# A change to a kernel

A Trainium2 kernel in Tile for eight cores. Each change is traced through the code before it is run; then its result is given, and at the end why.

## The inputs

From the reference program:

~~~python
D_MODEL = 1024
BATCH = 1
SEQ = 1024
DEPTH = 1
N_META = 16
BLOCK = 128
PAD_FRONT = BLOCK - N_META
WINDOW = 128
A_HEADS = 4
A_QK_DIM = 64
A_V_DIM = 2 * A_QK_DIM
A_WIDTH = A_HEADS * A_V_DIM
B_HEADS = 8
B_KV_HEADS = 2
B_GROUP = B_HEADS // B_KV_HEADS
B_HEAD_DIM = 64
B_WIDTH = B_HEADS * B_HEAD_DIM
B_KV_WIDTH = B_KV_HEADS * B_HEAD_DIM
N_BUCKETS = 32
MAX_DISTANCE = 128
N_BIAS_HEADS = A_HEADS + B_HEADS
EPS = 1e-6
NEG = -1e30
COLS = [A_HEADS * 2 * A_QK_DIM, A_HEADS * 2 * A_QK_DIM, A_WIDTH, A_WIDTH,
        B_WIDTH, B_KV_WIDTH, B_KV_WIDTH, B_WIDTH, D_MODEL, D_MODEL]
SPLITS = [int(v) for v in np.cumsum(COLS)[:-1]]
D_IN = int(sum(COLS))
kernel_name = "hybrid_diffattn_swa_gated_encoder"
_drawn_inputs = setup_float32
def setup_float32(seed: int = 0) -> dict:
    key = jax.random.key(0)
    ks = jax.random.split(key, 20)
    f32 = jnp.float32
    nrm = lambda k, shape, s: jax.random.normal(k, shape, f32) * s
    return {
        "x": nrm(ks[0], (BATCH, SEQ, D_MODEL), 1.0),
        "meta_tokens": nrm(ks[1], (N_META, D_MODEL), 1.0),
        "rel_bias": nrm(ks[2], (N_BUCKETS, N_BIAS_HEADS), 0.5),
        "pre_norm_g": 1.0 + nrm(ks[3], (DEPTH, D_MODEL), 0.01),
        "w_in": nrm(ks[4], (DEPTH, D_MODEL, D_IN), D_MODEL ** -0.5),
        "b_in": nrm(ks[5], (DEPTH, D_IN), 0.01),
        "lambda_q1": nrm(ks[6], (DEPTH, A_QK_DIM), 0.1),
        "lambda_k1": nrm(ks[7], (DEPTH, A_QK_DIM), 0.1),
        "lambda_q2": nrm(ks[8], (DEPTH, A_QK_DIM), 0.1),
        "lambda_k2": nrm(ks[9], (DEPTH, A_QK_DIM), 0.1),
        "subln_g": 1.0 + nrm(ks[10], (DEPTH, A_V_DIM), 0.01),
        "sink": nrm(ks[11], (DEPTH, B_HEADS), 0.5),
        "w_out_a": nrm(ks[12], (DEPTH, A_WIDTH, D_MODEL), A_WIDTH ** -0.5),
        "w_out_b": nrm(ks[13], (DEPTH, B_WIDTH, D_MODEL), B_WIDTH ** -0.5),
        "w_out": nrm(ks[14], (DEPTH, D_MODEL, D_MODEL), D_MODEL ** -0.5),
        "post_norm_g": 1.0 + nrm(ks[15], (DEPTH, D_MODEL), 0.01),
    }
def setup_float32(seed=0):
    import zlib
    import numpy as np
    out = dict(_drawn_inputs(seed))
    spreads = {}
    factors = {'pre_norm_g': 3.955,
     'lambda_q1': 2.953,
     'lambda_k2': 8.0,
     'subln_g': 42.779,
     'sink': 64.0,
     'post_norm_g': 46.146,
     'b_in': 4.591}
    for name, (base, spread) in spreads.items():
        noise = np.random.default_rng([zlib.crc32(name.encode()), seed]).standard_normal(out[name].shape)
        drawn = base * np.exp(spread * noise) if base else spread * noise
        out[name] = __import__('jax').numpy.asarray(drawn.astype(out[name].dtype))
    for name, factor in factors.items():
        out[name] = (out[name] * factor).astype(out[name].dtype)
    return out
def setup_inputs():
    return {k: jnp.asarray(v).astype(jnp.bfloat16) for k, v in setup_float32(0).items()}
~~~

## The kernel

This version passes the check below. Parts that the changes do not touch are left out, as marked.

~~~python
import numpy as np
import ml_dtypes
import concourse.bass as bass
import concourse.tile as tile
from concourse import mybir
from concourse.libnrt import get_dma_mask_from_physical, logical_to_physical_core_id, PhysicalAddress
from concourse.kernels.custom_comms.operand import DstId, remote_transfer
AF = mybir.ActivationFunctionType
OP = mybir.AluOpType
BF = mybir.dt.bfloat16
F32 = mybir.dt.float32
EPS = 1e-6
BIG = 1e30
M0 = 1040
MA = 2064
# ... lines 16 to 22 left out
def _selectors():
    sel = np.zeros((2, 53, 28 + 384), np.float32)
    for s in range(2):
# ... lines 26 to 28 left out
        for c, r in enumerate(rows):
            sel[s, r, c] = 1.0
        for i, r in enumerate([8 + 2 * s, 9 + 2 * s, 52]):
            sel[s, r, 28 + 128 * i:28 + 128 * (i + 1)] = 1.0
    return sel
C_QA, C_KA, C_ZA, C_QB, C_ZB, C_G, C_KB, C_PRE, C_SUB = 0, 2, 4, 6, 8, 10, 18, 19, 27
def kernel(tc, ins, outs):
    nc = tc.nc
    x = ins["x"][0]
    w_in = ins["w_in"][0]
    b_in = ins["b_in"]
    out = outs[0][0]
    POOL = [mybir.EngineType.Pool]
    V, S, G, T, sy = nc.vector, nc.scalar, nc.gpsimd, nc.tensor, nc.sync
    BFN = ml_dtypes.bfloat16
# ... lines 44 to 49 left out
    msk[0, 0, :112] = BIG
    msk[3, 1, :] = BIG
    msk[:, 0, :] -= 0.0
    msk = np.where(msk > 0, BIG, -BIG)
    c_msk = nc.inline_tensor(msk.reshape(4, 256).astype(BFN), name="c_msk")
    c_sel = nc.inline_tensor(_selectors().reshape(106, 412).astype(BFN), name="c_sel")
    scrA = nc.dram_tensor("scrA", [4, MA], BF)
    scrS = nc.dram_tensor("scrS", [8, 1024], BF)
    with (
        tc.sbuf_pool(name="per", bufs=1) as per,
# ... lines 60 to 65 stand in the diff
        def big(shape, dt):
            t_ = wk.tile([128, 2080], F32, name="big", tag="big")
            n = int(np.prod(shape[1:]))
            v = t_[0:shape[0], 0:n] if dt == F32 else t_[0:shape[0], :].bitcast(dt)[:, 0:n]
            if len(shape) == 3:
                v = v.rearrange("p (a b) -> p a b", a=shape[1])
            return v
        def pm(shape, dt=F32):
            return psM.tile(shape, dt, name="m", tag="m")
        def psum2():
            return psS.tile([128, 2, 512], F32, name="s", tag="s")
        kall = P("kall", [128, 4, 2, 256])
        vall = P("vall", [128, 4, 2, 256])
        kvprev = P("kvprev", [128, 200])
        kvnext = P("kvnext", [128, 200])
        ogr = [[P(f"ogr{t}{ab}", [128, 2, 128]) for ab in range(2)] for t in range(2)]
        mixr = [P(f"mixr{t}", [128, 4, 128]) for t in range(2)]
        orc = [P(f"orc{t}", [128, 3, 1024]) for t in range(2)]
        idj = P("idj", [128, 384])
        xt = P("xt", [128, 2, 1024])
        xm = P("xm", [16, 1024])
        oh = P("oh", [32, 512])
        relb = P("relb", [32, 12])
# ... lines 89 to 104 stand in the diff
        wv3 = w_in.rearrange("(k p) c -> p k c", p=128)
        gated = []
        def gate(*tiles):
            for g_ in tiles:
                V.memset(g_[0:1, 0, 0:1], 0.0)
        def wtile(name, n):
            return P(name, [128, 8, n])
        def wload(t, segs):
            o = 0
            for off, w in segs:
# ... lines 115 to 191 stand in the diff
            + [y[:] for y in mixr] + [o[:] for o in orc],
            sems=13,
        ) as cc:
            semK, semV, semB = cc.sems[0:3]
            semO = [cc.sems[3:5], cc.sems[5:7]]
            semM = cc.sems[7:9]
            semF = [cc.sems[9:11], cc.sems[11:13]]
            def send(plan, after=None):
                for arm in tc.SwitchCoreId(POOL, n=256):
                    lg = arm.logical
# ... lines 202 to 204 left out
                    for (dr, dst, src, sem, n) in plan(r):
                        pd = logical_to_physical_core_id(lg - r + dr, arm.node_id_4, trn_type="TRN2")
                        items.append((get_dma_mask_from_physical(psrc, pd), pd, dst, src, sem, n))
                    items.sort(key=lambda it: bin(it[0]).count("1"))
                    taken = 0
                    tr = []
                    for (mask, pd, dst, src, sem, n) in items:
# ... lines 212 to 218 left out
                        tr.append(remote_transfer(dst_ids=[DstId(rid=pa.rid, pnc=pa.pnc)], dma_engine_mask=m,
                                                  remote_sem=sem.sem, src=src, dst=dst))
                    if tr:
                        cc.remote_dma_fused(tr)
                    if after:
                        after(r)
            wqb = wtile("wqb", 256)
            wza, wzb = wtile("wza", 256), wtile("wzb", 256)
            wgb, wga = wtile("wgb", 512), wtile("wga", 512)
            E = P("E", [128, 2, 1168])
            EB = P("EB", [128, 2, 4, 384])
            woa, wob = P("woa", [128, 4, 512]), P("wob", [128, 4, 512])
            wo = P("wo", [128, 8, 1024])
            mk = P("mk", [128, 2, 128])
# ... lines 233 to 245 stand in the diff
                                                           [[1, 128], [1024, 4], [1, 384]]))
            def load_woab(t, src):
                v = src.rearrange("(k p) c -> p k c", p=128)
                for i, off in enumerate([s * 2, 2 - s * 2]):
                    sy.dma_start(out=t[:, 2 * i:2 * i + 2, :], in_=v[:, bass.ds(off, 2), bass.ds(s * 512, 512)])
            def load_wo(i):
                wov = ins["w_out"][0].rearrange("(k p) c -> p k c", p=128)
                sy.dma_start(out=wo[:, 4 * i:4 * i + 4, :], in_=wov[:, bass.ds(s * 4 if i == 0 else 4 - s * 4, 4), :])
            def load_gpost():
                sy.dma_start(out=gpost[:], in_=ins["post_norm_g"][:, :].partition_broadcast(128))
            def wload_h(t, off, h):
                sy.dma_start(out=t[:, :, h * 256:(h + 1) * 256], in_=wv3[:, :, bass.ds(off + h * 256, 256)])
            grp = lambda r: [4 * (r // 4) + i for i in range(4)]
            def proj(w, h, n, m0=128):
                ps = pm([128, 512])
                for k in range(8):
# ... lines 262 to 269 stand in the diff
                S.activation(out=kas[:, h, :], in_=ps[:, 0:256], func=AF.Identity, bias=c)
                for m in range(2):
                    V.tensor_scalar(out=kbd[m * 64:(m + 1) * 64, h, m * 16:(m + 1) * 16],
                                    in0=ps[m * 64:(m + 1) * 64, 256:272],
                                    scalar1=c[m * 64:(m + 1) * 64, :], scalar2=None, op0=OP.add)
            send(lambda r: [(d, kall[:, r % 4], kas[:], semK, 4) for d in grp(r)])
            cc.wait_inc(semK, 16, acquire=[kall[:]])
# ... lines 277 to 284 stand in the diff
                c0 = [0, 128, 144][t]
                ps = pm([128, 512])
                for k in range(8):
                    T.matmul(ps[:, 0:320], lhsT=hnT[:, k, c0:c0 + 128], rhs=wv[:, k, :], start=(k == 0), stop=(k == 7))
                V.tensor_tensor(out=vas[:, t, :] if t < 2 else vam[:], in0=ps[:, 0:256], in1=vbias[:, 0:256], op=OP.add)
                V.tensor_tensor(out=kvb[:, t, 128:192], in0=ps[:, 256:320], in1=vbias[:, 256:320], op=OP.add)
                if t == 0:
                    gate(wza)
                    wload(wza, [(s * 256 + 1536, 256)])
            send(lambda r: [(d, vall[:, r % 4], vas[:], semV, 4) for d in grp(r)])
            cc.wait_inc(semV, 16, acquire=[vall[:]])
            V.memset(EB[0:1, 0, 0, 0:1], 0.0)
            load_eb()
            qaT = P("qaT", [128, 2, 256])
            qbT = P("qbT", [128, 2, 256])
            def qproj(w, dst, h, cb):
                ps = proj(w, h, 256)
                V.tensor_scalar(out=dst[:, h, :].rearrange("p (t q) -> p t q", t=2),
                                in0=ps[:, 0:256].rearrange("p (t q) -> p t q", t=2)[:, :, ::-1],
                                scalar1=cols[:, cb + h:cb + h + 1], scalar2=-0.125, op0=OP.add, op1=OP.mult)
            for h in range(2):
                qproj(wqa, qaT, h, C_QA)
            ps = proj(wkb, 0, 272)
            ckb = cols[:, C_KB:C_KB + 1]
            S.activation(out=kvb[:, 0:2, 0:128], in_=ps[:, 0:256].rearrange("p (t q) -> p t q", t=2), func=AF.Identity, bias=ckb)
            S.activation(out=kvb[:, 2, 112:128], in_=ps[:, 256:272], func=AF.Identity, bias=ckb)
            def nbr(r):
                b, jj = 4 * (r // 4), r % 4
                lo = (b + jj - 1, kvnext[:], kvb[:, 0, :], semB, 8) if jj else (r, kvprev[:], kvb[:, 2, :], semB, 8)
                hi = (b + jj + 1, kvprev[:], kvb[:, 1, :], semB, 8) if jj < 3 else (r, kvnext[:], kvb[:, 0, :], semB, 8)
                return [lo, hi]
            send(nbr)
# ... lines 317 to 338 stand in the diff
                ps = proj(w, h, 256)
                th = wk.tile([128, 256], BF, name="th")
                S.activation(out=th[:], in_=ps[:, 0:256], func=AF.Tanh, bias=hcols[:, cb:cb + 1], scale=0.5)
                zb = wk.tile([128, 256], BF, name="zb")
                S.activation(out=zb[:], in_=ps[:, 0:256], func=AF.Identity, bias=cols[:, cb:cb + 1])
                V.scalar_tensor_tensor(out=zs[:, i, :], in0=th[:], scalar=1.0, in1=zb[:], op0=OP.add, op1=OP.mult)
            thg = P("thg", [128, 8, 256])
# ... lines 346 to 381 stand in the diff
                    V.tensor_tensor(out=rl[:, 1:2], in0=rl[:, 1:2], in1=neglam[:], op=OP.mult)
                    u.D = wk.tile([128, 2, 128], BF, name="D")
                    for m in range(2):
                        V.tensor_scalar(out=u.D[:, m, :], in0=J, scalar1=rl[:, m:m + 1], scalar2=None, op0=OP.mult)
                    u.aT = wk.tile([128, 9, 128], BF, name="aT", tag="pT")
                def tr(u, g):
                    pt = pm([128, 3, 128])
                    for b in range(3):
                        blk = 3 * g + b
                        for m in range(2):
# ... lines 392 to 398 stand in the diff
                    u.op = pm([128, 128])
                    for blk in range(9):
# ... lines 401 to 416 stand in the diff
                    T.transpose(pt[:], u.on[:], ID)
                    V.scalar_tensor_tensor(out=ogs[t][0][:, h, :], in0=pt[:], scalar=gsub[:],
                                           in1=zs[:, h, t * 128:(t + 1) * 128], op0=OP.mult, op1=OP.mult)
                    if h == 1:
                        og_send(t, 0)
# ... lines 422 to 447 stand in the diff
                        S.activation(out=u.PB[:, h, :], in_=u.ssb[:, h, :], func=AF.Exp, bias=u.mn[:, h:h + 1], scale=-1.0)
                def d(u):
                    pass
                def tr(u, g):
                    if g == 2:
                        return
                    pt = pm([128, 2, 3, 128], BF)
# ... lines 455 to 464 stand in the diff
                    vb = [kvprev[:, 128:193], kvb[:, 0, 128:193], kvb[:, 1, 128:193]] if t == 0 else \
                         [kvb[:, 0, 128:193], kvb[:, 1, 128:193], kvnext[:, 128:193]]
                    for h in range(4):
                        for b in range(3):
                            T.matmul(u.op[:, h, :], lhsT=u.pT[:, h, b, :], rhs=vb[b], start=(b == 0), stop=(b == 2))
# ... lines 470 to 476 stand in the diff
                    V.tensor_tensor(out=u.on[:], in0=u.op[:, :, 0:64], in1=rl[:].unsqueeze(2).broadcast_to([128, 4, 64]), op=OP.mult)
                def f2(u):
                    t = u.t
                    pt = pm([128, 2, 128], BF)
                    for pr in range(2):
                        T.transpose(pt[:, pr, :], u.on[:, 2 * pr:2 * pr + 2, :].rearrange("p h d -> p (h d)"), ID)
                    V.tensor_tensor(out=ogs[t][1][:], in0=pt[:], in1=zs[:, 2:4, t * 128:(t + 1) * 128], op=OP.mult)
                    og_send(t, 1)
            def og_send(t, ab):
# ... lines 486 to 488 left out
            def yhalf(t, ab):
                w = wob if ab else woa
                ps = pm([128, 4, 128])
                first = True
                for src, ko in ((ogs[t][ab], 0), (ogr[t][ab], 2)):
                    for c in range(4):
                        for k in range(2):
                            T.matmul(ps[:, c, :], lhsT=w[:, ko + k, c * 128:(c + 1) * 128], rhs=src[:, k, :],
                                     start=first, stop=(ko == 2 and k == 1 and c == 3), skip_group_check=True)
                            first = False
                m_ = wk.tile([128, 4, 128], BF, name=f"mx{ab}")
                for c in range(0, 4, 2):
                    V.scalar_tensor_tensor(out=m_[:, c:c + 2], in0=thg[:, 4 * ab + c:4 * ab + c + 2, t * 128:(t + 1) * 128],
                                           scalar=1.0, in1=ps[:, c:c + 2], op0=OP.add, op1=OP.mult)
                    if (t, 1 - ab) in mxs:
                        if c == 0:
                            mxs[t] = P(f"mix{t}", [128, 4, 128])
                        V.tensor_tensor(out=mxs[t][:, c:c + 2], in0=m_[:, c:c + 2], in1=mxs[t, 1 - ab][:, c:c + 2], op=OP.add)
# ... lines 507 to 511 left out
            def wo_mm(t, half):
                if half == 0:
                    ys[t] = psum2()
                src = mixr[t] if half else mxs[t]
                for n in range(2):
                    for k in range(4):
                        T.matmul(ys[t][:, n, :], lhsT=src[:, k, :], rhs=wo[:, 4 * half + k, n * 512:(n + 1) * 512],
                                 start=(half == 0 and k == 0), stop=(half == 1 and k == 3), skip_group_check=True)
            def final(t):
                zg = big([128, 2, 512], F32)
                junk = wk.tile([128, 512], BF, name="junkF")
                ss = wk.tile([128, 2], F32, name="ssF")
                for n in range(2):
                    S.activation(out=junk[:], in_=ys[t][:, n, :], func=AF.Square, scale=0.5 / 32.0, accum_out=ss[:, n:n + 1])
                    V.scalar_tensor_tensor(out=zg[:, n, :], in0=ys[t][:, n, :], scalar=0.5, in1=gpost[:, n * 512:(n + 1) * 512],
                                           op0=OP.mult, op1=OP.mult)
                ms = wk.tile([128, 1], F32, name="msF")
                V.scalar_tensor_tensor(out=ms[:], in0=ss[:, 0:1], scalar=EPS, in1=ss[:, 1:2], op0=OP.add, op1=OP.add)
                rs = wk.tile([128, 1], F32, name="rsF")
                G.tensor_tensor(out=rs[:], in0=ms[:], in1=mhalf[:, 0:1], op=OP.pow)
                fo = P(f"fo{t}", [128, 1024])
                ov = out.rearrange("(j t p) f -> t p j f", j=4, t=2)
                for n in range(2):
                    cs = slice(n * 512, (n + 1) * 512)
                    V.scalar_tensor_tensor(out=fo[:, cs], in0=zg[:, n, :], scalar=rs[:], in1=xt[:, t, cs], op0=OP.mult, op1=OP.add)
# ... lines 537 to 540 left out
                with tc.If(pid == 0):
                    for n in range(2):
                        cs = slice(n * 512, (n + 1) * 512)
                        sy.dma_start(out=ov[t, :, 0, cs], in_=fo[:, cs])
                        sy.dma_start(out=ov[t, :, 1:4, cs], in_=orc[t][:, :, cs])
            A = {(t, h): UnitA(t, h) for t in range(2) for h in range(2)}
            B = [UnitB(t) for t in range(2)]
            units = [A[0, 0], A[0, 1], B[0], A[1, 0], A[1, 1], B[1], None]
            q = lambda h: (lambda: qproj(wqb, qbT, h, C_QB))
# ... lines 550 to 558 stand in the diff
                        gate(wgb[:, :, h * 256:])
                        wload_h(wgb, s * 512 + 4352, h)
                elif i == 1:
                    for h in range(2):
                        gate(wga[:, :, h * 256:])
                        wload_h(wga, s * 512 + 3328, h)
                elif i == 2:
                    gate(woa)
                    load_woab(woa, ins["w_out_a"][0])
                    load_woab(wob, ins["w_out_b"][0])
                elif i == 3:
                    gate(wo)
                    load_wo(0)
                    load_gpost()
# ... lines 573 to 604 stand in the diff
            final(0)
            yhalf(1, 1)
            mix_send(1)
            wo_mm(1, 0)
            wo_mm(1, 1)
            final(1)
~~~

## The check

Each version is built for the chip and then run in the instruction-level simulator with its race detector on. The run must end, and the outputs must be finite and agree with the reference within bounds. A version can fail by a data race, a semaphore race, a deadlock, NaN or inf, wrong values, a read of memory that it has not written, or a refusal by the build. The simulator fills memory that was never written with NaN and refuses most reads of bytes that still belong to an earlier tile. Tile gives a tile its slot at its first write; tiles of one tag take their slots in the order in which the code first writes them, while other ready work may be reordered; a deadlock over slots is found when the kernel is built.

## Change 1, to the kernel above

~~~diff
--- before.py
+++ after.py
@@ -60,6 +60,7 @@
         tc.sbuf_pool(name="wk", bufs=2) as wk,
         tc.psum_pool(name="ps", bufs=2) as psS,
         tc.psum_pool(name="pm", bufs=4) as psM,
+        tc.manual_schedule(),
     ):
         def P(name, shape, dt=BF, tag=None):
             return per.tile(shape, dt, name=name, tag=tag or name)
@@ -89,16 +90,29 @@
         brow = P("brow", [53, 128])
         for t in range(2):
             S.dma_start(out=xt[:, t, :], in_=x[t * 128:(t + 1) * 128, :])
+        S.dma_start(out=xm[:], in_=ins["meta_tokens"][:, :])
+        S.dma_start(out=brow[0:42, :], in_=b_in.rearrange("o (r p) -> (o r) p", p=128))
+        S.dma_start(out=brow[42:50, :], in_=ins["pre_norm_g"].rearrange("o (r p) -> (o r) p", p=128))
+        S.dma_start(out=brow[50:51, :], in_=ins["subln_g"][:, :])
         S.dma_start(out=idj[:], in_=c_idj[:, :])
-        S.dma_start(out=xm[:], in_=ins["meta_tokens"][:, :])
         ID = idj[:, 0:128]
         J = idj[:, 128:256]
         J2 = idj[:, 256:384]
         G.dma_start(out=relb[:], in_=ins["rel_bias"][:, :])
         G.dma_start(out=oh[:], in_=c_oh[:, :])
-        G.dma_start(out=brow[42:50, :], in_=ins["pre_norm_g"].rearrange("o (r p) -> (o r) p", p=128))
-        G.dma_start(out=brow[0:42, :], in_=b_in.rearrange("o (r p) -> (o r) p", p=128))
-        G.dma_start(out=brow[50:51, :], in_=ins["subln_g"][:, :])
+        hnT = P("hnT", [128, 8, 272])
+        mhalf = P("mhalf", [128, 2], F32)
+        G.memset(mhalf[:], -0.5)
+        LA = P("LA", [12, MA])
+        LB = P("LB", [12, 1024])
+        G.memset(LB[:], BIG)
+        kbd = P("kbd", [128, 2, 32])
+        G.memset(kbd[:], 0.0)
+        kvb = P("kvb", [128, 3, 200])
+        G.memset(kvb[:], 2.0)
+        Pp = [P(f"P{i}", [128, 2, 1152]) for i in range(2)]
+        for p_ in Pp:
+            G.memset(p_[:, :, 0:112], 0.0)
         pid = sy.partition_id()
         s = sy.snap(pid // 4)
         j = sy.snap(pid % 4)
@@ -115,77 +129,108 @@
                 sy.dma_start(out=t[:, :, o:o + w], in_=wv3[:, :, bass.ds(off, w)])
                 o += w
         bflat = b_in[0]
-        wka = wtile("wka", 256)
-        wload(wka, [(s * 256 + 512, 256)])
         sel = P("sel", [53, 412])
         sy.dma_start(out=sel[:], in_=c_sel[bass.ds(s * 53, 53), :])
         sy.dma_start(out=brow[51:53, :].rearrange("r (a p) -> r a p", a=2),
                      in_=bass.AP(b_in, bflat[bass.ds(s * 64 + 2560, 64)].offset, [[128, 2], [0, 2], [1, 64]]))
+        wka = wtile("wka", 256)
+        wload(wka, [(s * 256 + 512, 256)])
         wv = wtile("wv", 320)
         wload(wv, [(s * 256 + 1024, 256), (s * 64 + 2688, 64)])
         wqa = wtile("wqa", 256)
         wload(wqa, [(s * 256, 256)])
         wkb = wtile("wkb", 128)
         wload(wkb, [(s * 64 + 2560, 64), (s * 64 + 2560, 64)])
-        lps = pm([128, 512])
-        T.matmul(lps[0:12, :], lhsT=relb[:, :], rhs=oh[:, :], start=True, stop=True)
-        lin = P("lin", [12, 512])
-        V.tensor_copy(out=lin[:], in_=lps[0:12, :])
-        LA = P("LA", [12, MA])
-        LB = P("LB", [12, 1024])
-        c_lo = M0 - 256
-        G.memset(LB[:], BIG)
-        V.tensor_copy(out=LA[:, 0:c_lo], in_=lin[:, 0:1].broadcast_to([12, c_lo]))
-        V.tensor_copy(out=LA[:, c_lo:c_lo + 512], in_=lin[:])
-        V.tensor_copy(out=LA[:, c_lo + 512:MA], in_=lin[:, 511:512].broadcast_to([12, MA - c_lo - 512]))
-        V.tensor_copy(out=LB[:, 384:641], in_=lin[:, 128:385])
-        G.dma_start(out=scrA[:, :], in_=LA[0:4, :])
-        G.dma_start(out=scrS[:, :], in_=LB[4:12, :])
-        hnT = P("hnT", [128, 8, 272])
-        mhalf = P("mhalf", [128, 2], F32)
-        G.memset(mhalf[:], -0.5)
-        cols_ps = pm([128, 28])
-        T.matmul(cols_ps[:], lhsT=brow[:], rhs=sel[:, 0:28], start=True, stop=True)
+        def bias_lines():
+            lps = pm([128, 512])
+            T.matmul(lps[0:12, :], lhsT=relb[:, :], rhs=oh[:, :], start=True, stop=True)
+            lin = P("lin", [12, 512])
+            S.copy(out=lin[:], in_=lps[0:12, :])
+            c_lo = M0 - 256
+            S.copy(out=LA[:, 0:c_lo], in_=lin[:, 0:1].broadcast_to([12, c_lo]))
+            S.copy(out=LA[:, c_lo:c_lo + 512], in_=lin[:])
+            S.copy(out=LA[:, c_lo + 512:MA], in_=lin[:, 511:512].broadcast_to([12, MA - c_lo - 512]))
+            S.copy(out=LB[:, 384:641], in_=lin[:, 128:385])
+            G.dma_start(out=scrA[:, :], in_=LA[0:4, :])
+            G.dma_start(out=scrS[:, :], in_=LB[4:12, :])
         cols = P("cols", [128, 28], F32)
-        V.tensor_copy(out=cols[:], in_=cols_ps[:])
         hcols = P("hcols", [128, 28], F32)
-        V.tensor_scalar(out=hcols[:], in0=cols_ps[:], scalar1=0.5, scalar2=None, op0=OP.mult)
         gpre = P("gpre", [128, 8])
-        V.tensor_copy(out=gpre[:], in_=cols_ps[:, C_PRE:C_PRE + 8])
         gsub = P("gsub", [128, 1], F32)
-        V.tensor_scalar(out=gsub[:], in0=cols_ps[:, C_SUB:C_SUB + 1], scalar1=0.4, scalar2=None, op0=OP.mult)
         vbias = P("vbias", [128, 320])
-        vb_ps = pm([128, 384])
-        for i in range(3):
-            T.matmul(vb_ps[:, 128 * i:128 * (i + 1)], lhsT=sel[:, 28 + 128 * i:28 + 128 * (i + 1)], rhs=brow[:], start=True, stop=True)
+        def columns():
+            cols_ps = pm([128, 28])
+            T.matmul(cols_ps[:], lhsT=brow[:], rhs=sel[:, 0:28], start=True, stop=True)
+            vb_ps = pm([128, 384])
+            for i in range(3):
+                T.matmul(vb_ps[:, 128 * i:128 * (i + 1)], lhsT=sel[:, 28 + 128 * i:28 + 128 * (i + 1)], rhs=brow[:],
+                         start=True, stop=True)
+            V.tensor_copy(out=gpre[:], in_=cols_ps[:, C_PRE:C_PRE + 8])
+            V.tensor_copy(out=cols[:], in_=cols_ps[:])
+            V.tensor_scalar(out=hcols[:], in0=cols_ps[:], scalar1=0.5, scalar2=None, op0=OP.mult)
+            V.tensor_scalar(out=gsub[:], in0=cols_ps[:, C_SUB:C_SUB + 1], scalar1=0.4, scalar2=None, op0=OP.mult)
+            return vb_ps
+        class Norm:
+            def __init__(u, src, ntok, col0):
+                u.src, u.n, u.col0 = src, ntok, col0
+            def stat(u, on_dve=False):
+                n, src = u.n, u.src
+                bg = wk.tile([128, 1024], BF, name="junk", tag="pT")
+                u.ss = wk.tile([128, 1], F32, name="ss")
+                if on_dve:
+                    V.tensor_tensor_reduce(out=bg[0:n, :], in0=src[0:n, :], in1=src[0:n, :], scale=1.0, scalar=0.0,
+                                           op0=OP.mult, op1=OP.add, accum_out=u.ss[0:n, :])
+                else:
+                    S.activation(out=bg[0:n, :], in_=src[0:n, :], func=AF.Square, accum_out=u.ss[0:n, :])
+            def rstd(u):
+                n = u.n
+                ms = wk.tile([128, 1], F32, name="ms", bufs=3)
+                V.tensor_scalar(out=ms[0:n, :], in0=u.ss[0:n, :], scalar1=1.0 / 1024, scalar2=EPS, op0=OP.mult, op1=OP.add)
+                u.rs = wk.tile([128, 1], F32, name="rs", bufs=3)
+                G.tensor_tensor(out=u.rs[0:n, :], in0=ms[0:n, :], in1=mhalf[0:n, 0:1], op=OP.pow)
+            def diag(u):
+                n = u.n
+                rh = wk.tile([128, 1], BF, name="rh")
+                V.tensor_copy(out=rh[0:n, :], in_=u.rs[0:n, :])
+                rl = wk.tile([128, 1], F32, name="rl0")
+                V.tensor_tensor(out=rl[0:n, :], in0=u.rs[0:n, :], in1=rh[0:n, :], op=OP.subtract)
+                u.D = wk.tile([128, 2, 128], BF, name="D", bufs=3)
+                V.tensor_tensor(out=u.D[0:n, 0, 0:n], in0=ID[0:n, 0:n], in1=rh[0:n, :].broadcast_to([n, n]), op=OP.mult)
+                V.tensor_scalar(out=u.D[0:n, 1, 0:n], in0=ID[0:n, 0:n], scalar1=rl[0:n, :], scalar2=None, op0=OP.mult)
+            def mm(u):
+                n, src = u.n, u.src
+                u.pt = psum2()
+                for kk in range(2):
+                    pv = u.pt[:, kk, :].rearrange("p (k n) -> p k n", k=4)
+                    for k in range(4):
+                        for m in range(2):
+                            T.matmul(pv[:, k, 0:n], lhsT=src[0:n, (4 * kk + k) * 128:(4 * kk + k + 1) * 128],
+                                     rhs=u.D[0:n, m, 0:n], start=(m == 0), stop=(m == 1))
+            def evac(u):
+                n = u.n
+                for kk in range(2):
+                    pv = u.pt[:, kk, :].rearrange("p (k n) -> p k n", k=4)
+                    V.tensor_tensor(out=hnT[:, 4 * kk:4 * kk + 4, u.col0:u.col0 + n], in0=pv[:, :, 0:n],
+                                    in1=gpre[:, 4 * kk:4 * kk + 4].unsqueeze(2).broadcast_to([128, 4, n]), op=OP.mult)
+        nm, n0, n1 = Norm(xm, 16, 256), Norm(xt[:, 0, :], 128, 0), Norm(xt[:, 1, :], 128, 128)
+        n0.stat()
+        nm.stat(True)
+        n1.stat()
+        n0.rstd()
+        nm.rstd()
+        n0.diag()
+        nm.diag()
+        n1.rstd()
+        n0.mm()
+        vb_ps = columns()
+        nm.mm()
+        n1.diag()
+        n0.evac()
+        nm.evac()
+        n1.mm()
+        n1.evac()
         V.tensor_copy(out=vbias[:], in_=vb_ps[:, 0:320])
-        def norm_T(src, ntok, col0):
-            bg = wk.tile([128, 1024], BF, name="junk", tag="pT")
-            ss = wk.tile([128, 1], F32, name="ss")
-            S.activation(out=bg[0:ntok, :], in_=src[0:ntok, :], func=AF.Square, accum_out=ss[0:ntok, :])
-            ms = wk.tile([128, 1], F32, name="ms")
-            V.tensor_scalar(out=ms[0:ntok, :], in0=ss[0:ntok, :], scalar1=1.0 / 1024, scalar2=EPS, op0=OP.mult, op1=OP.add)
-            rs = wk.tile([128, 1], F32, name="rs")
-            G.tensor_tensor(out=rs[0:ntok, :], in0=ms[0:ntok, :], in1=mhalf[0:ntok, 0:1], op=OP.pow)
-            rh = wk.tile([128, 1], BF, name="rh")
-            V.tensor_copy(out=rh[0:ntok, :], in_=rs[0:ntok, :])
-            rl = wk.tile([128, 1], F32, name="rl0")
-            V.tensor_tensor(out=rl[0:ntok, :], in0=rs[0:ntok, :], in1=rh[0:ntok, :], op=OP.subtract)
-            D = wk.tile([128, 2, 128], BF, name="D")
-            V.tensor_tensor(out=D[0:ntok, 0, 0:ntok], in0=ID[0:ntok, 0:ntok], in1=rh[0:ntok, :].broadcast_to([ntok, ntok]), op=OP.mult)
-            V.tensor_scalar(out=D[0:ntok, 1, 0:ntok], in0=ID[0:ntok, 0:ntok], scalar1=rl[0:ntok, :], scalar2=None, op0=OP.mult)
-            pt = psum2()
-            for kk in range(2):
-                pv = pt[:, kk, :].rearrange("p (k n) -> p k n", k=4)
-                for k in range(4):
-                    for m in range(2):
-                        T.matmul(pv[:, k, 0:ntok], lhsT=src[0:ntok, (4 * kk + k) * 128:(4 * kk + k + 1) * 128],
-                                 rhs=D[0:ntok, m, 0:ntok], start=(m == 0), stop=(m == 1))
-                V.tensor_tensor(out=hnT[:, 4 * kk:4 * kk + 4, col0:col0 + ntok], in0=pv[:, :, 0:ntok],
-                                in1=gpre[:, 4 * kk:4 * kk + 4].unsqueeze(2).broadcast_to([128, 4, ntok]), op=OP.mult)
-        norm_T(xt[:, 0, :], 128, 0)
-        norm_T(xt[:, 1, :], 128, 128)
-        norm_T(xm, 16, 256)
+        bias_lines()
         with tc.collective(
             replica_groups=[list(range(8))],
             shared_outs=[kall[:], vall[:], kvprev[:], kvnext[:]] + [o[:] for tt in ogr for o in tt]
@@ -233,13 +278,13 @@
             nsink = P("nsink", [128, 4])
             gpost = P("gpost", [128, 1024])
             lamv = P("lamv", [128, 4, 64])
+            sy.dma_start(out=mk[:].rearrange("p a c -> p (a c)"), in_=c_msk[bass.ds(j, 1), :].partition_broadcast(128))
+            sy.dma_start(out=nsink[:], in_=ins["sink"][:, bass.ds(s * 4, 4)].partition_broadcast(128))
             sy.dma_start(out=E[:], in_=bass.AP(scrA, scrA[bass.ds(s * 2, 1), bass.ds(769 - j * 256, 1168)].offset,
                                                [[1, 128], [MA, 2], [1, 1168]]))
             def load_small():
-                sy.dma_start(out=mk[:].rearrange("p a c -> p (a c)"), in_=c_msk[bass.ds(j, 1), :].partition_broadcast(128))
-                sy.dma_start(out=nsink[:], in_=ins["sink"][:, bass.ds(s * 4, 4)].partition_broadcast(128))
-                for i, nm in enumerate(["lambda_q1", "lambda_k1", "lambda_q2", "lambda_k2"]):
-                    sy.dma_start(out=lamv[:, i, :], in_=ins[nm][:, :].partition_broadcast(128))
+                for i, nm_ in enumerate(["lambda_q1", "lambda_k1", "lambda_q2", "lambda_k2"]):
+                    sy.dma_start(out=lamv[:, i, :], in_=ins[nm_][:, :].partition_broadcast(128))
             def load_eb():
                 for t in range(2):
                     sy.dma_start(out=EB[:, t], in_=bass.AP(scrS, scrS[bass.ds(s * 4, 1), 257:257 + 384].offset,
@@ -262,8 +307,6 @@
                     T.matmul(ps[:, 0:n], lhsT=w[:, k, h * m0:(h + 1) * m0], rhs=hnT[:, k, 0:n], start=(k == 0), stop=(k == 7))
                 return ps
             kas = P("kas", [128, 2, 256])
-            kbd = P("kbd", [128, 2, 32])
-            G.memset(kbd[:], 0.0)
             for h in range(2):
                 ps = proj(wka, h, 272)
                 c = cols[:, C_KA + h:C_KA + h + 1]
@@ -277,8 +320,6 @@
             load_small()
             gate(wqb)
             wload(wqb, [(s * 256 + 2048, 256)])
-            kvb = P("kvb", [128, 3, 200])
-            G.memset(kvb[:], 2.0)
             vas = P("vas", [128, 2, 256])
             vam = P("vam", [128, 256])
             for t in range(3):
@@ -317,22 +358,23 @@
             cc.wait_inc(semB, 16, acquire=[kvprev[:], kvnext[:]])
             V.memset(wzb[0:1, 0, 0:1], 0.0)
             wload(wzb, [(s * 256 + 2816, 256)])
-            lp = P("lp", [128, 2, 64], F32)
-            G.tensor_tensor(out=lp[:], in0=lamv[:, 0::2, :], in1=lamv[:, 1::2, :], op=OP.mult)
-            ls = P("ls", [128, 2], F32)
-            V.tensor_reduce(out=ls[:], in_=lp[:], axis=mybir.AxisListType.X, op=OP.add)
-            le = P("le", [128, 2], F32)
-            S.activation(out=le[:], in_=ls[:], func=AF.Exp)
             neglam = P("neglam", [128, 1], F32)
-            V.tensor_tensor(out=neglam[:], in0=le[:, 1:2], in1=le[:, 0:1], op=OP.subtract)
-            V.tensor_scalar(out=neglam[:], in0=neglam[:], scalar1=-(0.8 - 0.6), scalar2=None, op0=OP.add)
-            V.tensor_tensor(out=EB[:, 0, :, 0:128], in0=EB[:, 0, :, 0:128],
-                            in1=mk[:, 0:1, :].broadcast_to([128, 4, 128]), op=OP.max)
-            V.tensor_tensor(out=EB[:, 1, :, 256:384], in0=EB[:, 1, :, 256:384],
-                            in1=mk[:, 1:2, :].broadcast_to([128, 4, 128]), op=OP.max)
-            V.tensor_scalar(out=nsink[:], in0=nsink[:], scalar1=-1.0, scalar2=None, op0=OP.mult)
             nsf = P("nsf", [128, 4], F32)
-            V.tensor_copy(out=nsf[:], in_=nsink[:])
+            def setup():
+                lp = P("lp", [128, 2, 64], F32)
+                G.tensor_tensor(out=lp[:], in0=lamv[:, 0::2, :], in1=lamv[:, 1::2, :], op=OP.mult)
+                ls = P("ls", [128, 2], F32)
+                V.tensor_reduce(out=ls[:], in_=lp[:], axis=mybir.AxisListType.X, op=OP.add)
+                le = P("le", [128, 2], F32)
+                S.activation(out=le[:], in_=ls[:], func=AF.Exp)
+                V.tensor_tensor(out=neglam[:], in0=le[:, 1:2], in1=le[:, 0:1], op=OP.subtract)
+                V.tensor_scalar(out=neglam[:], in0=neglam[:], scalar1=-(0.8 - 0.6), scalar2=None, op0=OP.add)
+                V.tensor_tensor(out=EB[:, 0, :, 0:128], in0=EB[:, 0, :, 0:128],
+                                in1=mk[:, 0:1, :].broadcast_to([128, 4, 128]), op=OP.max)
+                V.tensor_tensor(out=EB[:, 1, :, 256:384], in0=EB[:, 1, :, 256:384],
+                                in1=mk[:, 1:2, :].broadcast_to([128, 4, 128]), op=OP.max)
+                V.tensor_scalar(out=nsink[:], in0=nsink[:], scalar1=-1.0, scalar2=None, op0=OP.mult)
+                V.tensor_copy(out=nsf[:], in_=nsink[:])
             zs = P("zs", [128, 4, 256])
             def zproj(i):
                 w, h, cb = (wza, i, C_ZA + i) if i < 2 else (wzb, i - 2, C_ZB + i - 2)
@@ -346,36 +388,36 @@
             def gproj(i):
                 ps = proj(wga if i < 4 else wgb, i % 4, 256)
                 S.activation(out=thg[:, i, :], in_=ps[:, 0:256], func=AF.Tanh, bias=hcols[:, C_G + i:C_G + i + 1], scale=0.5)
-            Pp = [P(f"P{i}", [128, 2, 1152]) for i in range(2)]
-            for p_ in Pp:
-                G.memset(p_[:, :, 0:112], 0.0)
             ogs = [[P(f"ogs{t}{ab}", [128, 2, 128]) for ab in range(2)] for t in range(2)]
             class UnitA:
                 def __init__(u, t, h):
-                    u.t, u.h = t, h
-                def mm(u):
+                    u.t, u.h, u.sp = t, h, [None, None]
+                def mm(u, hf):
                     t, h = u.t, u.h
-                    u.sm = pm([128, 512])
                     q = qaT[:, h, t * 128:(t + 1) * 128]
-                    u.sp = [psum2() for _ in range(2)]
-                    for hf in range(2):
-                        for m in range(2):
-                            T.matmul(u.sp[m][:, hf, :], lhsT=q[m * 64:m * 64 + 64, :],
-                                     rhs=kall[m * 64:m * 64 + 64, 2 * hf:2 * hf + 2, h, :], start=True, stop=True)
-                    T.matmul(u.sm[:, 0:32], lhsT=q, rhs=kbd[:, h, :], start=True, stop=True)
-                    u.ssb = big([128, 2, 1040], F32)
-                    u.mm_ = wk.tile([128, 2], F32, name="mm")
-                    u.mn = wk.tile([128, 2], F32, name="mn")
-                    u.l = wk.tile([128, 2], F32, name="l")
-                def sx(u, m):
+                    u.sp[hf] = psum2()
+                    for m in range(2):
+                        T.matmul(u.sp[hf][:, m, :], lhsT=q[m * 64:m * 64 + 64, :],
+                                 rhs=kall[m * 64:m * 64 + 64, 2 * hf:2 * hf + 2, h, :], start=True, stop=True)
+                    if hf == 0:
+                        u.sm = pm([128, 512])
+                        T.matmul(u.sm[:, 0:32], lhsT=q, rhs=kbd[:, h, :], start=True, stop=True)
+                        u.ssb = big([128, 2, 1040], F32)
+                        u.mn = wk.tile([128, 3, 2], F32, name="mn")
+                        u.l = wk.tile([128, 2], F32, name="l")
+                def sx(u, hf, ms=(0, 1)):
                     off, h = 128 * (1 - u.t), u.h
-                    V.tensor_tensor_reduce(out=u.ssb[:, m, 0:16], in0=u.sm[:, m * 16:(m + 1) * 16], in1=E[:, h, off:off + 16],
-                                           scale=1.0, scalar=3e38, op0=OP.add, op1=OP.min, accum_out=u.mm_[:, m:m + 1])
-                    V.tensor_tensor_reduce(out=u.ssb[:, m, 16:1040], in0=u.sp[m][:].rearrange("p a b -> p (a b)"),
-                                           in1=E[:, h, off + 16:off + 1040], scale=1.0, scalar=u.mm_[:, m:m + 1],
-                                           op0=OP.add, op1=OP.min, accum_out=u.mn[:, m:m + 1])
-                    S.activation(out=Pp[h][:, m, 112:1152], in_=u.ssb[:, m, :], func=AF.Exp, bias=u.mn[:, m:m + 1], scale=-1.0,
-                                 accum_out=u.l[:, m:m + 1])
+                    for m in ms:
+                        if hf == 0:
+                            V.tensor_tensor_reduce(out=u.ssb[:, m, 0:16], in0=u.sm[:, m * 16:(m + 1) * 16], in1=E[:, h, off:off + 16],
+                                                   scale=1.0, scalar=3e38, op0=OP.add, op1=OP.min, accum_out=u.mn[:, 0, m:m + 1])
+                        c = 16 + 512 * hf
+                        V.tensor_tensor_reduce(out=u.ssb[:, m, c:c + 512], in0=u.sp[hf][:, m, :], in1=E[:, h, off + c:off + c + 512],
+                                               scale=1.0, scalar=u.mn[:, hf, m:m + 1], op0=OP.add, op1=OP.min,
+                                               accum_out=u.mn[:, hf + 1, m:m + 1])
+                        if hf == 1:
+                            S.activation(out=Pp[h][:, m, 112:1152], in_=u.ssb[:, m, :], func=AF.Exp, bias=u.mn[:, 2, m:m + 1],
+                                         scale=-1.0, accum_out=u.l[:, m:m + 1])
                 def d(u):
                     rl = wk.tile([128, 2], F32, name="rl")
                     V.reciprocal(out=rl[:], in_=u.l[:])
@@ -392,7 +434,7 @@
                             T.matmul(pt[:, b, :], lhsT=Pp[u.h][:, m, blk * 128:(blk + 1) * 128], rhs=u.D[:, m, :],
                                      start=(m == 0), stop=(m == 1))
                     if g == 2:
-                        V.tensor_copy(out=u.aT[:, 3 * g:3 * g + 3, :], in_=pt[:])
+                        u.ev = lambda: V.tensor_copy(out=u.aT[:, 3 * g:3 * g + 3, :], in_=pt[:])
                     else:
                         S.copy(out=u.aT[:, 3 * g:3 * g + 3, :], in_=pt[:])
                 def o(u):
@@ -401,16 +443,18 @@
                         v = vam[:, u.h * 128:(u.h + 1) * 128] if blk == 0 else \
                             vall[:, (blk - 1) // 2, (blk - 1) % 2, u.h * 128:(u.h + 1) * 128]
                         T.matmul(u.op[:], lhsT=u.aT[:, blk, :], rhs=v, start=(blk == 0), stop=(blk == 8))
-                def f1(u):
-                    ss = wk.tile([128, 1], F32, name="ssA")
+                def sq(u):
+                    u.ss = wk.tile([128, 1], F32, name="ssA")
                     junk = wk.tile([128, 128], BF, name="junkA")
-                    S.activation(out=junk[:], in_=u.op[:], func=AF.Square, accum_out=ss[:])
+                    S.activation(out=junk[:], in_=u.op[:], func=AF.Square, accum_out=u.ss[:])
+                def ms(u):
                     ms = wk.tile([128, 1], F32, name="msA")
-                    V.tensor_scalar(out=ms[:], in0=ss[:], scalar1=1.0 / 128, scalar2=EPS, op0=OP.mult, op1=OP.add)
-                    rs = wk.tile([128, 1], F32, name="rsA")
-                    G.tensor_tensor(out=rs[:], in0=ms[:], in1=mhalf[:, 0:1], op=OP.pow)
+                    V.tensor_scalar(out=ms[:], in0=u.ss[:], scalar1=1.0 / 128, scalar2=EPS, op0=OP.mult, op1=OP.add)
+                    u.rs = wk.tile([128, 1], F32, name="rsA")
+                    G.tensor_tensor(out=u.rs[:], in0=ms[:], in1=mhalf[:, 0:1], op=OP.pow)
+                def nrm(u):
                     u.on = wk.tile([128, 128], BF, name="onA")
-                    V.tensor_scalar(out=u.on[:], in0=u.op[:], scalar1=rs[:], scalar2=None, op0=OP.mult)
+                    V.tensor_scalar(out=u.on[:], in0=u.op[:], scalar1=u.rs[:], scalar2=None, op0=OP.mult)
                 def f2(u):
                     t, h = u.t, u.h
                     pt = pm([128, 128], BF)
@@ -422,26 +466,26 @@
             class UnitB:
                 def __init__(u, t):
                     u.t = t
-                def mm(u):
+                def mm(u, pr):
                     t = u.t
-                    u.sp = []
+                    if pr == 0:
+                        u.sp = [None, None]
+                        u.ssb = big([128, 4, 385], F32)
+                        u.mn = wk.tile([128, 4], F32, name="mnb")
+                        u.PB = wk.tile([128, 4, 385], BF, name="PB")
                     kb = [kvprev[:, 0:128], kvb[:, 0, 0:128], kvb[:, 1, 0:128]] if t == 0 else \
                          [kvb[:, 0, 0:128], kvb[:, 1, 0:128], kvnext[:, 0:128]]
-                    for pr in range(2):
-                        sp = psum2()
-                        u.sp.append(sp)
-                        for c in range(3):
-                            for hh in range(2):
-                                T.matmul(sp[:, hh, c * 128:(c + 1) * 128],
-                                         lhsT=qbT[hh * 64:hh * 64 + 64, pr, t * 128:(t + 1) * 128],
-                                         rhs=kb[c][hh * 64:hh * 64 + 64, :], start=True, stop=True)
-                    u.ssb = big([128, 4, 385], F32)
-                    u.mn = wk.tile([128, 4], F32, name="mnb")
-                    G.tensor_copy(out=u.ssb[:, :, 384:385], in_=nsf[:].unsqueeze(2))
-                    u.PB = wk.tile([128, 4, 385], BF, name="PB")
-                    u.pT = wk.tile([128, 4, 3, 128], BF, name="pTb", tag="pT")
-                def sx(u, pr):
-                    for hh in range(2):
+                    sp = u.sp[pr] = psum2()
+                    for c in ((1, 2, 0) if t == 0 else (0, 1, 2)):
+                        for hh in range(2):
+                            T.matmul(sp[:, hh, c * 128:(c + 1) * 128],
+                                     lhsT=qbT[hh * 64:hh * 64 + 64, pr, t * 128:(t + 1) * 128],
+                                     rhs=kb[c][hh * 64:hh * 64 + 64, :], start=True, stop=True)
+                def sx(u, pr, ms=(0, 1)):
+                    if pr == 0:
+                        V.tensor_copy(out=u.ssb[:, :, 384:385], in_=nsf[:].unsqueeze(2))
+                        u.pT = wk.tile([128, 4, 3, 128], BF, name="pTb", tag="pT")
+                    for hh in ms:
                         h = 2 * pr + hh
                         V.tensor_tensor_reduce(out=u.ssb[:, h, 0:384], in0=u.sp[pr][:, hh, 0:384], in1=EB[:, u.t, h, :], scale=1.0,
                                                scalar=nsf[:, h:h + 1], op0=OP.add, op1=OP.min, accum_out=u.mn[:, h:h + 1])
@@ -455,10 +499,10 @@
                     for hh in range(2):
                         for b in range(3):
                             T.transpose(pt[:, hh, b, :], u.PB[:, 2 * g + hh, b * 128:(b + 1) * 128], J)
-                    if g == 0:
-                        V.tensor_copy(out=u.pT[:, 0:2], in_=pt[:])
+                    if g == 1:
+                        u.ev = lambda: V.tensor_copy(out=u.pT[:, 2:4], in_=pt[:])
                     else:
-                        S.copy(out=u.pT[:, 2:4], in_=pt[:])
+                        S.copy(out=u.pT[:, 0:2], in_=pt[:])
                 def o(u):
                     t = u.t
                     u.op = pm([128, 4, 65])
@@ -470,7 +514,11 @@
                             if b == 0:
                                 T.matmul(u.op[:, h, 64:65], lhsT=J2, rhs=u.PB[:, h, 384:385], start=False, stop=False,
                                          skip_group_check=True)
-                def f1(u):
+                def sq(u):
+                    pass
+                def ms(u):
+                    pass
+                def nrm(u):
                     rl = wk.tile([128, 4], F32, name="rlb")
                     V.reciprocal(out=rl[:], in_=u.op[:, :, 64:65].rearrange("p h o -> p (h o)"))
                     u.on = wk.tile([128, 4, 64], BF, name="onb")
@@ -550,9 +598,8 @@
             z = lambda i: (lambda: zproj(i))
             g = lambda i: (lambda: gproj(i))
             y = lambda t, ab: (lambda: yhalf(t, ab))
-            f_a = [[q(0), q(1), z(0)], [z(1)], [z(3)], [g(4), g(5)], [g(7)], [g(2), g(3)], []]
-            f_b = [[], [z(2)], [], [g(6)], [g(0), g(1)], [y(0, 0), y(0, 1)], []]
-            prev = prev2 = None
+            f_a = [[q(0), q(1), z(0)], [z(1)], [z(2)], [g(4)], [g(7)], [g(2)], []]
+            f_b = [[setup], [z(3)], [g(5)], [g(6)], [g(0), g(1)], [g(3), y(0, 0), y(0, 1)], []]
             def late(i):
                 if i == 0:
                     for h in range(2):
@@ -573,32 +620,45 @@
                 elif i == 4:
                     gate(wo[:, 4:])
                     load_wo(1)
+            prev = prev2 = None
+            units[0].mm(0)
             for i, u in enumerate(units):
                 if u:
-                    u.mm()
                     u.sx(0)
+                    u.mm(1)
                     late(i)
                 if prev2:
-                    prev2.f2()
+                    prev2.ms()
+                if prev:
+                    prev.d()
                 for f in f_a[i]:
                     f()
                 if prev:
-                    prev.d()
-                    prev.tr(0)
-                    prev.tr(1)
-                    if u is None or True:
-                        prev.tr(2)
+                    for g_ in range(3):
+                        prev.tr(g_)
+                if prev2:
+                    prev2.nrm()
+                if u:
+                    u.sx(1, (0,))
+                if prev:
+                    prev.ev()
+                if u:
+                    u.sx(1, (1,))
+                    if units[i + 1]:
+                        units[i + 1].mm(0)
+                if prev2:
+                    prev2.f2()
                 for f in f_b[i]:
                     f()
-                if u:
-                    u.sx(1)
                 if i == 5:
                     mix_send(0)
                 if prev:
                     prev.o()
-                    prev.f1()
+                    prev.sq()
                 prev2, prev = prev, u
             wo_mm(0, 0)
+            B[1].ms()
+            B[1].nrm()
             B[1].f2()
             wo_mm(0, 1)
             yhalf(1, 0)
~~~

### Trace

1. The hunks in order, without judgement.
   - `tc.manual_schedule()` joins the context list.
   - Loads of xm and brow move from the G queue to the S queue. Memsets of LB, kbd, kvb and Pp move to the front on G.
   - sel and brow rows 51-52 load before wka. The bias table becomes `bias_lines()` with ScalarE copies, and the column vectors become `columns()`.
   - `norm_T` becomes class Norm, with stages interleaved over xm and both halves of xt (wk tags pT, ss, ms, rs, rh, rl0, D; psum tag s).
   - mk and nsink load before E. Lambda and mask work becomes `setup()`.
   - UnitA.mm is split by key half and chains minima in mn[128,3,2]. UnitB.mm is split by pair.
   - f1 splits into sq, ms and nrm. The last `tr` evacuation is deferred to `u.ev`.
   - The f_a and f_b lists and the main loop are reordered.

2. Are all brow rows written before `T.matmul(cols_ps[:], lhsT=brow[:], ...)`? Rows 0-41, 42-49 and 50 come from S, and rows 51-52 from sy, each under the same tile. All precede `columns()` in the code, so Tile places the DMA waits. The row sum is 53, matching the tile.

3. Norm, PSUM tag s (2 slots). n0.mm takes slot 0 and nm.mm slot 1. n1.mm comes after `n0.evac()`, the last reader of slot 0. n0.evac needs gpre, written in `columns()` after n0.mm. VectorE order is n0.diag, nm.diag, n1.rstd, gpre, n1.diag, n0.evac; TensorE order is n0.mm, columns, nm.mm, n1.mm. Each edge points backward, so there is no cycle here.

4. Norm, tag ss. `u.ss = wk.tile([128, 1], F32, name="ss")` has no bufs, so two slots apply. The order is n0.stat (ss1), nm.stat (ss2), n1.stat (ss3), then n0.rstd, which reads ss1. Thus ss3's first write needs a slot whose last reader stands later in the text. Does that lock? n1.stat is on ScalarE; nm.stat and n0.rstd are on VectorE and do not depend on n1.stat. ScalarE waits, VectorE runs nm.stat, then n0.rstd frees ss1, and ScalarE goes on. With order kept per engine there is no cycle. Only an allocator that walks all engines in one single order would stick. The printed lines do not say which rule the manual schedule follows, so this remains a risk rather than a proven fault.

5. Other Norm tags. junk on tag pT has no reader, so it frees after its write. rs and ms carry `bufs=3`. D carries 3 here and the default in UnitA; there are three D tiles in Norm, and n1.diag follows n0.mm and nm.mm in the text anyway, so two slots would do. How the pool treats two bufs values for one tag is not shown.

6. Operand rules. nm.stat uses `tensor_tensor_reduce` with two SBUF inputs, both starting at partition 0, so the quadrant hazard that the Trainium skill's VectorE page describes does not arise. Its accumulator is fp32. ScalarE reads lps in PSUM, which is allowed. GpSimd touches only SBUF: memsets, pow and lp. The ssb seed copy moved from G to V and stays in SBUF.

7. E and scrA. `G.dma_start(out=scrA...)` waits for ScalarE copies of LA, which wait for lps on TensorE. sy waits at the E load for scrA. mk and nsink go ahead of it and need only j and s. G's memset of LB precedes `S.copy(out=LB[:, 384:641]...)` on the same tile, so the BIG surround survives.

8. UnitA scores. `u.sp[hf][:, m, :]` is one bank of 512 fp32: two key cores times 256. Columns: hf=0 writes 16..527 and hf=1 writes 528..1039, so ssb 0..1039 is full. E's highest index for t=0 is 128+528+512 = 1168, exactly its width. The minima go mn[:,0] (meta), mn[:,1], mn[:,2]; each `scalar=u.mn[:, hf, m:m+1]` was written one step before. exp uses mn[:,2] over the whole row, which is the true minimum.

9. Slots of tag s in the loop. unit0.mm(0) takes A; at i=0, sx(0) reads A, mm(1) takes B, sx(1) reads B, and unit1.mm(0) takes A after its reader. i=1 repeats that. For UnitB at i=2, mm(0) was issued at the end of i=1's sx(1), sx(0) follows, then mm(1). At i=5 `units[6]` is None and nothing is opened. wo_mm then takes a freed slot.

10. Tag m, four slots. At i=3 the live tiles are prev2.op (A01, from o at i=2) and sm of A10. sx(0) frees sm. g(4) takes one and is evacuated; tr(0) and tr(1) are copied by ScalarE; tr(2) stays live until `prev.ev()`. Could five be live? op plus tr(2) plus one or two in evacuation gives four at most, and nrm frees op before the next sm, f2's pt and prev.o. By strict rotation op, g(4), tr0, tr1, tr2 would put tr2 on op's slot; its reader nrm is on VectorE and needs only ms, not tr2, so even that resolves.

11. Deferred closure. `u.ev = lambda: ...pt[:]` captures the pt of that call's frame: g=2 for A, g=1 for B, whose g=2 call returns early. `prev.ev()` precedes `prev.o()`, so aT and pT are complete before the matmuls read them.

12. Producers before first reads. setup runs in f_b[0]: neglam is read by A00.d at i=1, and nsf and EB at i=2. q(0), q(1) run at i=0, while B0.mm(0) comes at i=1. z(0) at i=0 serves f2 of A00 at i=2; z(1) at i=1 serves A01 at i=3; z(2) at i=2 and z(3) at i=1 serve B0's f2 at i=4. g(4) to g(7) run at i=3, 2, 3, 4; g(0), g(1) at i=4; g(2), g(3) at i=5, with y(0,0) after them.

13. Reuse across iterations. Pp[0] is written by A00 at i=0, read at i=1 and rewritten at i=3; Pp[1] at 1, 2 and 4. ssA, l, mn, PB and big each have their readers ahead of the third writer. A11's f2 runs at i=6, and B1's nrm and f2 after the loop, so og_send covers all four pairs.

14. Sends. og_send's body and the waits for ogr are left out. All cores run the same order, and kas, vas and kvb are written before their sends. Nothing printed alters a semaphore count: semK, semV and semB still wait for 16.

15. Weighing. No race, stale read or bad value follows from the printed lines. The riskiest access is n1.stat's third ss tile in two slots. `n0.rstd()` closes it, because it runs on VectorE and GpSimd independently of that ScalarE write. A build-time slot deadlock is the remaining danger if the manual schedule allocates in one global order. The forecast is that the version passes, with that reservation.

Verdict before the run: it passes the check (chance of passing: 62 in 100).

### Result

The version was refused by the build.

~~~text
AssertionError: In a pool, same tags must have the same bufs, align_bytes and offset, but bufs 2 != 3 or align_bytes 32 != 32 or offset None != None for D
~~~

## Trying a fix

The message names tag `D`, and only its bufs term differs: 2 against 3. Align 32 and offset None agree on both sides. A `wk` tile without a `tag` takes its name as tag, so two lines share tag `D`. `Norm.diag` asks for `name="D", bufs=3`, a value the change added. `UnitA.d` gives no bufs and gets the pool's 2. `n0.diag()` opens the tag with 3, and the first `prev.d()` of a UnitA then asks for 2. Step 5 of the trace saw both values and left the outcome open. While both requests share tag `D`, the repair must give them one count. Stating 3 in `UnitA.d` keeps the three tiles that the norm stages ask for; dropping the 3 would undo part of the change. The other printed tiles with bufs=3, `ms` and `rs`, have no second request, since later ones are named `msA`, `rsA`, `msF` and `rsF`.

~~~diff
--- before.py
+++ after.py
@@ -423,5 +423,5 @@
                     V.reciprocal(out=rl[:], in_=u.l[:])
                     V.tensor_tensor(out=rl[:, 1:2], in0=rl[:, 1:2], in1=neglam[:], op=OP.mult)
-                    u.D = wk.tile([128, 2, 128], BF, name="D")
+                    u.D = wk.tile([128, 2, 128], BF, name="D", bufs=3)
                     for m in range(2):
                         V.tensor_scalar(out=u.D[:, m, :], in0=J, scalar1=rl[:, m:m + 1], scalar2=None, op0=OP.mult)
~~~

Both requests for tag `D` now carry bufs 3, so the assertion holds. The third slot of 512 bytes per partition was already asked for by `Norm.diag`, and more slots cannot add a wait. The doubt is what the assertion hid: `n1.stat()` writes a third `ss` tile in two slots before `n0.rstd()` stands in the code, which locks if the manual schedule places slots in one global order. Per-engine order resolves it, so a pass is likelier than not. Chance of passing: 70 in 100.

The patched version passed the check.

The run confirms that one count for the shared tag clears the refusal, and that the three `ss` tiles build in two slots. It was a simulator run, not a run on a chip. The patch cures the fault, adds no ordering and gives up no part of the change. The `UnitA` tiles now share the third slot. Whether the norm stages need three `D` tiles was not tested. Dropping `bufs=3` from `Norm.diag` would also make the two counts agree; that version was not run.

## Why change 1 failed

The rule comes from the message: within one pool, all tiles of one tag must ask for the same `bufs`, `align_bytes` and `offset`; here only `bufs` differed. A tile without `tag=` takes its name as tag, and one without `bufs=` asks for the pool's default.

In the passing kernel, `norm_T` wrote `D = wk.tile([128, 2, 128], BF, name="D")` with no `bufs`, so both users of the tag agreed on the pool's default of 2.

On a chip. The build refuses this version, so no program exists and nothing reaches a chip.

The trace in hindsight. Step 5 went wrong. It saw the pair, then closed with "How the pool treats two bufs values for one tag is not shown", and step 15 left the point out of the weighing. Two counts for one tag, whose tiles share one set of slots, already contradict each other, and the diff had just introduced the second count.

Steps 4 and 15 put the build risk on tag `ss` instead. The patched version keeps those three `ss` tiles in two slots and passed.

Two smaller errors: step 1 says that the load of xm moves from G, but it was already on S. Step 10 treats the unit transposed at i=3 as having a live third group. That unit is `B[0]`, whose `tr` returns at `g == 2` and defers the copy for `g == 1`.

To carry over. When a change adds or alters `bufs=` on a tile, or adds a tile under a tag already in use, list every other tile of that pool with the same tag or default name, and check that each asks for the same count; a tile that says nothing takes the pool's default.
